# A change to a kernel

A Trainium2 kernel in raw Bass. Each change is traced through the code before it is run; then its result is given, and at the end why.

## The inputs

From the reference program:

~~~python
D_MODEL = 1024
BATCH = 1
SEQ = 256
DEPTH = 1
POOL_WINDOWS = (2, 4, 8, 16)
POOL_GROUPS = 4
POOL_GROUP_DIM = 128
POOL_WIDTH = POOL_GROUPS * POOL_GROUP_DIM
ATTN_HEADS = 8
ATTN_HEAD_DIM = 128
ATTN_WIDTH = ATTN_HEADS * ATTN_HEAD_DIM
KV_DIM = ATTN_HEAD_DIM
IDX_HEADS = 4
IDX_DIM = 64
TOPK_MAX = 256
Q_BLOCK = 128
N_BUCKETS = 32
MAX_DISTANCE = 128
N_MEM = 256
MEM_HEADS = 4
MEM_HEAD_DIM = 128
MEM_WIDTH = MEM_HEADS * MEM_HEAD_DIM
D_FF = -(-8 * D_MODEL // (3 * 256)) * 256
EPS = 1e-6
IN_SPLITS = (POOL_WIDTH, ATTN_WIDTH, KV_DIM, KV_DIM, IDX_HEADS * IDX_DIM, IDX_DIM, IDX_HEADS, D_MODEL, D_MODEL)
IN_WIDTH = sum(IN_SPLITS)
DEPTH_2 = 2
N_A_LAYERS = DEPTH_2 // 2
N_B_LAYERS = DEPTH_2 - N_A_LAYERS
DN_ALPHA = (2.0 * DEPTH_2) ** 0.25
DN_BETA = (8.0 * DEPTH_2) ** -0.25
LN_EPS = 1e-5
FFN_DIM = int(math.ceil(8 * D_MODEL / 3 / 256)) * 256
SGU_HIDDEN = 4 * D_MODEL
SGU_HALF = SGU_HIDDEN // 2
SGU_GROUPS = 8
SGU_GROUP_DIM = SGU_HALF // SGU_GROUPS
def setup_inputs(seed=0):
    out = dict(first_inputs(seed))
    for name, value in second_inputs(seed + 1).items():
        if name != "x":
            out[name + "_2"] = value
    return out
def setup_inputs(seed=0):
    import zlib
    import numpy as np
    out = dict(_drawn_inputs(seed))
    spreads = {}
    factors = {'norm_mix_post': 3.62,
     'pool_scale': 3.472,
     'norm_mem_pre': 4.209,
     'norm_mem_kv': 2.9,
     'norm_mem_post': 4.056,
     'norm_ffn_pre': 3.812,
     'norm_ffn_post': 16.072,
     'rel_table_2': 4.115,
     'sgu_ln_g_2': 8.0,
     'sgu_ln_b_2': 51.23,
     'sgu_b_s_2': 4.786,
     'cmp_b1_2': 24.293}
    for name, (base, spread) in spreads.items():
        noise = np.random.default_rng([zlib.crc32(name.encode()), seed]).standard_normal(out[name].shape)
        drawn = base * np.exp(spread * noise) if base else spread * noise
        out[name] = jnp.asarray(drawn.astype(out[name].dtype))
    for name, factor in factors.items():
        out[name] = (out[name] * factor).astype(out[name].dtype)
    return out
~~~

## The kernel

This version passes the check below. Parts that the changes do not touch are left out, as marked.

~~~python
from contextlib import ExitStack
import numpy as np
import concourse.bass as bass
from concourse import mybir
F32 = mybir.dt.float32
F32R = mybir.dt.float32r
I32 = mybir.dt.int32
ALU = mybir.AluOpType
ACT = mybir.ActivationFunctionType
AX_X = mybir.AxisListType.X
P = 128
D = 1024
S = 256
# ... lines 14 to 17 left out
HEADS1, HEADS2 = 8, 16
NCMP = 15
BIG_NEG = -1e30
TAKEN = -3e38
TOPK = S // 4
EPS1, EPS2 = 1e-6, 1e-5
ALPHA = 4.0 ** 0.25
UNIT = 2048
# ... lines 26 to 42 stand in the diff
        c[:, K_ICNT + 16 * g:K_ICNT + 16 * g + 16] = 1.0 / np.minimum(np.arange(16) + 1, 2 << g)
    for j in range(4):
        c[32 * j:32 * j + 32, K_BLK + j] = 1.0
    for tb in range(2):
        for n in range(NCMP):
            c[:, K_CMASK + 16 * tb + n] = (16 * n + 31 <= t + P * tb)
    return c
def build(nc, A, out):
    ctx = ExitStack()
    with ctx:
        def sb(name, shape, dt=F32):
            return ctx.enter_context(nc.sbuf_tensor(name, shape, dt))
# ... lines 55 to 70 left out
        con = sb("con", [P, K_END])
# ... lines 72 to 84 left out
        big = sb("big", [P, 16384])
# ... lines 86 to 92 stand in the diff
            if len(dims) == 2:
                return a.rearrange("p (a b) -> p a b", b=dims[1])
            if len(dims) == 3:
                return a.rearrange("p (a b c) -> p a b c", b=dims[1], c=dims[2])
            if len(dims) == 4:
                return a.rearrange("p (a b c d) -> p a b c d", b=dims[1], c=dims[2], d=dims[3])
# ... lines 99 to 107 stand in the diff
        prob1 = carve(9728, 3, 384)
# ... lines 109 to 117 left out
        selmask = carve(14920, 384)
# ... lines 119 to 128 left out
        ws = carve(12288, 8, P)
# ... lines 130 to 136 stand in the diff
        v2 = carve(9216, 2, 2, S)
# ... lines 138 to 146 left out
        cmp_gr = carve(13216, 2, 4, P)
        cmp_w2 = carve(14240, 2, 2, P)
        cmp_x = carve(14752, 2, 256)
        tmpf = tmp[:, :, :].rearrange("p a b -> p (a b)")
        cmp_p = tmpf[:, 0:1024].rearrange("p (x n) -> p x n", n=32)
        cmp_pT = tmpf[:, 1024:2048].rearrange("p (g t) -> p g t", g=4)
        ident_loaded = sem("ident_loaded")
        const_loaded = sem("const_loaded")
# ... lines 155 to 157 left out
        bias1_loaded = sem("bias1_loaded")
        bias2_loaded = sem("bias2_loaded")
# ... lines 160 to 210 left out
        def unit(w, k0, kt, c0, cols):
            s = len(unit_loads) % RING
            dst = raw[:, s, 0:kt * cols].rearrange("p (k c) -> p k c", k=kt)
# ... lines 214 to 288 left out
        def plan(key, bank, split=False, times=1, unit=None):
            use[key] = (bank, fills[bank])
            fills[bank] += times
            if unit is None:
                signal[key] = (bank_full[bank], signals[bank] + 1)
                signals[bank] += times
            else:
                signal[key] = (w_used, unit + 1)
            if split:
                plan_split(key, times)
        def plan_split(key, times=1):
# ... lines 300 to 328 left out
        plan("kv", 1, unit=first["kv"])
        for j, b in enumerate((2, 3, 4)):
            plan(("dots", j), b)
# ... lines 332 to 342 stand in the diff
        plan_chunks(lambda c, tb: ("pp", c, tb), (4, 0), first["pp"], 1)
        for h in range(HEADS1):
# ... lines 345 to 378 left out
        plan_st("ln2")
# ... lines 380 to 393 stand in the diff
        plan_ffn(3)
        plan("k2", 4, unit=first["k2"])
# ... lines 396 to 408 left out
        for i in range(HEADS2 // 2):
# ... lines 410 to 421 left out
        def bank(key):
            return ps[:, use[key][0], :]
        def full(key, i=0):
            s, n = signal[key]
            return s, n + i
        def read(key, i=0):
            b, n = use[key]
            return bank_read[b], n + 1 + i
        def is_full(key):
            return bank_full[use[key][0]], 1
        def is_read(key):
            return bank_read[use[key][0]], 1
# ... lines 434 to 461 left out
        def _(sp):
            for tb in range(2):
                sp.dma_start(res[:, tb, :], A["x"][0, tb * P:tb * P + P, :]).then_inc(x_loaded[tb], 16)
            sp.dma_start(ident, A["shape_consts"][:, K_ID:K_ID + P]).then_inc(ident_loaded, 16)
            def slot_free(u):
                sp.wait_ge(wlo_ready, u - 2)
            def load_up(n, i, half, u, s):
                slot_free(u)
                dst = raw[:, s, :].rearrange("p (k g c) -> p k g c", k=4, g=2)
                for g in range(2):
                    w = SWIGLU[n][g][512 * half:512 * half + 512, bass.ds(FC * i, FC)]
                    sp.dma_start(dst[:, :, g, :], w.rearrange("(k p) c -> p k c", p=P)).then_inc(raw_loaded[s], 16)
            def load_down(n, i, u, s):
                slot_free(u)
                dst = slot_view(s, 2)
                w = SWIGLU[n][2][bass.ds(FC * i, FC), :].rearrange("(k p) c -> p k c", p=P)
                for h in range(2):
                    sp.dma_start(dst[:, h:h + 1, :], w[:, h:h + 1, :]).then_inc(raw_loaded[s], 16)
# ... lines 480 to 487 left out
            while u < UNITS:
                if unit_loads[u] is not None:
                    if u >= RING:
                        slot_free(u)
                    for dst, src in unit_loads[u]:
                        sp.dma_start(dst, src).then_inc(raw_loaded[u % RING], 16)
                    if u == 1:
                        sp.dma_start(con[:, K_ID + P:], A["shape_consts"][:, K_ID + P:]).then_inc(const_loaded, 16)
# ... lines 496 to 514 left out
        def _(pe):
            def room(key):
                b, n = use[key]
                if n:
                    pe.wait_ge(bank_read[b], n)
# ... lines 520 to 546 left out
            def turn_st(name, src, tb, q):
# ... lines 548 to 553 left out
                mm.then_inc(*is_full(key))
# ... lines 555 to 562 left out
            def by_block(parts, st=None, src=None, ahead=None):
                for tb in range(2):
                    if st is not None:
                        transpose_st(st, src, tb)
                    for u, kt, cols, k0, outs, keys, start, stop in parts:
# ... lines 568 to 582 left out
                        elif stop and keys[0] != keys[1]:
                            mm.then_inc(*is_full(keys[0]))
# ... lines 585 to 587 left out
            def chunked(u0, chunks, kt, keys, k0=0, c0=0, st=None, src=None, tail=False, waits=None, ahead=None,
# ... lines 589 to 593 left out
                while n < len(todo):
# ... lines 595 to 611 left out
                    if last:
                        mms[0].then_inc(*is_full(keys(c, 0)))
# ... lines 614 to 621 left out
            pe.matmul(bank("rows"), table[:, :], con[:, K_HOT:K_HOT + 512], start=True,
                      stop=True).then_inc(*is_full("rows"))
            room("kidx")
            u = first["kidx"]
            features(u, [(0, bank("kidx")[:, 0:S])]).then_inc(*is_full("kidx"))
# ... lines 627 to 638 left out
            mms = tokens([x[:, :, P:2 * P] for x in w],
                         [bank("kv")[:, S + tb * P:S + tb * P + P] for tb in range(2)], KD, 0, True, True)
# ... lines 641 to 647 left out
            mm.then_inc(*is_full(("dots", 0)))
            for j in range(2):
                room(("dots", 1 + j))
                pe.matmul(bank(("dots", 1 + j)), qidx[:, j, P:2 * P], kidx[:, :, :].rearrange("p a b -> p (a b)"),
                          start=True, stop=True).then_inc(*is_full(("dots", 1 + j)))
            def feature_pairs(name, n, k0=0, st=None):
                for j in range(n):
                    key = (name, j)
# ... lines 656 to 673 stand in the diff
            for j in range(2):
                room(("pool", j))
                for g in (2 * j, 2 * j + 1):
                    src = (winA, winB)[g % 2]
                    mm = pe.matmul(bank(("pool", j))[:, (g % 2) * S:(g % 2 + 1) * S], poolw[:, g, :],
                                   src[:, g, 16:272], start=True, stop=True)
                mm.then_inc(*is_full(("pool", j)))
            chunked(first["gate"] + 4, 1, KD, lambda c, tb: ("gate", c, tb), c0=3)
# ... lines 682 to 684 left out
            for t in range(HEADS1 + 3):
                h = t
                if h < HEADS1:
                    if h == 0:
                        pe.wait_ge(*read(("q", 3)))
# ... lines 690 to 696 stand in the diff
                if 0 <= h < HEADS1:
                    room(("T1", h))
# ... lines 699 to 705 stand in the diff
                    room(("O1", h))
# ... lines 707 to 710 left out
                    pe.matmul(O[:, P:S], v1[:, 1, :], pT[:, S:S + P], start=False,
                              stop=True).then_inc(*is_full(("O1", h)))
# ... lines 713 to 717 left out
            chunked(first["out"], 1, KD, lambda c, tb: ("y", "mix", tb, c), st="merged", src=tmp,
# ... lines 719 to 726 left out
            for t in range(4 + 3):
                h = t
                if h < 4:
# ... lines 730 to 736 left out
                    mm.then_inc(*is_full(("Lm", h)))
                h = t - 2
                if 0 <= h < 4:
# ... lines 740 to 746 left out
                    mm.then_inc(*is_full(("Tm", h)))
                h = t - 3
                if 0 <= h < 4:
# ... lines 750 to 754 left out
                    mm.then_inc(*is_full(("Om", h)))
# ... lines 756 to 758 left out
            def swiglu(n, name=None, src=None, ahead=None):
# ... lines 760 to 763 left out
                def gate_up(i, base, j, between=None):
                    for half in range(2):
# ... lines 766 to 768 left out
                        for tb, key in enumerate(up):
# ... lines 770 to 775 left out
                            if half == 1 and tb == 0:
                                mm.then_inc(*is_full(up[0]))
# ... lines 778 to 780 left out
                def down_block(w, x_hi, x_lo, tb, start=False, end=False, ahead=None):
                    for h in range(2):
# ... lines 783 to 788 left out
                        if end and (tb, h) != (1, 1):
                            mm.then_inc(*is_full(ykeys[tb][h]))
# ... lines 791 to 800 left out
                def turn(i):
# ... lines 802 to 809 left out
                    mm.then_inc(*is_full(hid))
                def turn_last(tb):
# ... lines 812 to 816 left out
                    mm.then_inc(*is_full(key))
# ... lines 818 to 841 left out
                down_block(w_last, *last, 1, end=True, ahead=ahead).then_inc(w_used, 1)
# ... lines 843 to 846 left out
            for j in range(2):
# ... lines 848 to 850 left out
                mm.then_inc(*is_full(("wsT", j)))
            for j in range(2):
# ... lines 853 to 856 left out
                mm.then_inc(*is_full(("bs", j)))
            chunked(first["sgv"] + 2, 3, KD, lambda c, tb: ("sgv", c, tb), c0=1)
            def mix(j):
# ... lines 860 to 866 left out
                mm.then_inc(*is_full(key))
# ... lines 868 to 880 left out
                    ahead=lambda: turn_st("ln1", res, 0, 0))
# ... lines 882 to 888 stand in the diff
                features(first["cin", slot], [(0, bank(key)[:, 0:S]), (P, bank(key)[:, S:2 * S])]).then_inc(w_used, 1)
# ... lines 890 to 901 left out
            def cmp_turn(slot):
# ... lines 903 to 905 left out
                for f in range(2):
                    mm = pe.transpose(bank(key)[:, 64 * f:64 * f + 60], cmp_x[0:60, slot, f * P:f * P + P],
# ... lines 908 to 920 stand in the diff
            for f in range(2):
                mm = pe.matmul(bank("kc")[:, 0:P], cmp_w2[:, 0, f, :],
                               cmp_g[:, f, :, :].rearrange("p a b -> p (a b)"), start=f == 0, stop=f == 1)
            mm.then_inc(*is_full("kc"))
# ... lines 925 to 929 left out
            keys2("k2")
# ... lines 931 to 949 left out
            def scores2(i):
# ... lines 951 to 953 left out
                for tb, y in ((0, 0), (1, 1), (1, 0), (0, 1)):
# ... lines 955 to 958 left out
                    else:
                        o = bank(("L2a", i))[:, S * y:S * y + S]
# ... lines 961 to 967 stand in the diff
                        mm.then_inc(even_scored, 1)
                mm.then_inc(*is_full(("L2a", i)))
            def cmp_scores(a):
# ... lines 971 to 974 left out
                for h in range(8 * a, 8 * a + 8):
# ... lines 976 to 981 left out
                    if h % 8 >= 6:
                        mm.then_inc(*is_full(key))
            def cmp_turn_p(a):
                pe.wait_ge(cmp_p_ready, a + 1)
                room(("Tc", a))
                for g in (2 * a, 2 * a + 1):
                    for tb in range(2):
                        c = ((g % 2) * 2 + tb) * P
                        x = (g * 2 + tb) * 4
                        mm = pe.transpose(bank(("Tc", a))[:, c:c + P],
                                          cmp_p[:, x:x + 4, :].rearrange("p a b -> p (a b)"), ident)
                mm.then_inc(*is_full(("Tc", a)))
            def turn2(i):
                for h in (2 * i, 2 * i + 1):
                    pe.wait_ge(prob_ready, ATT0["nsa"] + h + 1)
                    pe.wait_ge(prob_end_ready, h + 1)
                    pr = prob2[:, h % 6, :]
# ... lines 999 to 1007 stand in the diff
                for h in (2 * i, 2 * i + 1):
# ... lines 1009 to 1015 stand in the diff
                room(key)
# ... lines 1017 to 1024 left out
                for br in range(2):
                    for y in range(2):
                        pe.matmul(O[y][:, 0:S], v2[:, 0, br, g * 64:g * 64 + 64],
                                  probT2[:, y, br * S:br * S + S], start=False, stop=False)
                pe.wait_ge(*read(("T2b", i)))
                for br in range(2):
# ... lines 1031 to 1033 left out
                mm.then_inc(*is_full(key))
# ... lines 1035 to 1041 left out
            mm.then_inc(*is_full("vc"))
# ... lines 1043 to 1047 left out
            mm.then_inc(*is_full("g2T"))
            pe.wait_ge(*read("k2"))
# ... lines 1050 to 1077 left out
        def _(act):
            nxt = [0]
            chain = [0]
            def link(ins):
                chain[0] += 1
                ins.then_inc(act_step, 1)
                act.wait_ge(act_step, chain[0])
            def split(u, s, q, n=UNIT):
# ... lines 1086 to 1088 left out
                act.copy(whi[:, s, 0:n], raw[:, s, 0:n]).then_inc(whi_ready, 1)
# ... lines 1090 to 1102 left out
            def square(name, src, tb, junk):
                c = SQ[name, tb]
                act.activation(junk, src, ACT.Square, accum_out=sumsq[:, c:c + 1]).then_inc(sumsq_ready, 1)
# ... lines 1106 to 1126 left out
            act.copy(gb[:, 0, 0:512], bank("rows")).then_inc(*is_read("rows"))
            act.wait_ge(*read("rows"))
            act.dma_start(bias_rows[:, :], gb[:, 0, 0:512]).then_inc(rows_stored, 16)
# ... lines 1130 to 1133 left out
            link(act.copy(kidx[0:64, 0, :], bank("kidx")[0:64, 0:S]))
            act.copy(kidx[64:128, 1, :], bank("kidx")[0:64, 0:S]).then_inc(*is_read("kidx"))
            act.wait_ge(*full("widx"))
            act.mul(widx[:, :, :], bank("widx")[:, 0:8].rearrange("p (a b) -> p a b", a=2),
                    1.0 / 16).then_inc(*is_read("widx"))
# ... lines 1139 to 1163 stand in the diff
                gate_out(1 + c)
# ... lines 1165 to 1174 left out
            for t in range(HEADS1 + 4):
                h = t - 4
                if 0 <= h < HEADS1:
                    act.wait_ge(*full(("O1", h)))
                    act.copy(st_hi[:, h, :], bank(("O1", h))[:, 0:S]).then_inc(hi_rounded, 1)
# ... lines 1180 to 1187 left out
                if 0 <= h < HEADS1:
                    act.wait_ge(*full(("T1", h)))
                    act.copy(probT1[:, h % 2, :], bank(("T1", h))[:, 0:384]).then_inc(*is_read(("T1", h)))
# ... lines 1191 to 1219 left out
            act.copy(km[:, 0:2, :].rearrange("p a b -> p (a b)"), bank(("km", 0))).then_inc(*is_read(("km", 0)))
# ... lines 1221 to 1223 left out
            act.copy(km[:, 2:4, :].rearrange("p a b -> p (a b)"), bank(("km", 1))).then_inc(*is_read(("km", 1)))
            beside(first["vm"])
            beside(first["vm"] + 1)
            for tb in range(2):
                act.wait_ge(*full(("vm", tb)))
                act.copy(vm[:, tb, :], bank(("vm", tb))).then_inc(*is_read(("vm", tb)))
# ... lines 1230 to 1236 left out
            for t in range(4 + 4):
                h = t - 4
                if 0 <= h < 4:
                    act.wait_ge(*full(("Om", h)))
                    act.copy(st_hi[:, 8 + h, :], bank(("Om", h))[:, 0:S]).then_inc(hi_rounded, 1)
# ... lines 1242 to 1249 left out
                if 0 <= h < 4:
                    act.wait_ge(*full(("Tm", h)))
                    act.copy(probTm[:, h % 2, :], bank(("Tm", h))).then_inc(*is_read(("Tm", h)))
# ... lines 1253 to 1257 left out
            def swiglu(n, name=None, between=None):
# ... lines 1259 to 1273 left out
                def hidden_out(i):
                    act.wait_ge(*full(("hid", n), i))
                    act.copy(hid_hi[:, :, :].rearrange("p a b -> p (a b)"), bank(("hid", n))).then_inc(hi_rounded, 1)
# ... lines 1277 to 1331 left out
            def um_round(n):
                j = SGU_ORDER[n]
                act.wait_ge(u_mixed, n + 1)
                act.copy(st_hi[:, 2 * j:2 * j + 2, :], zu[:, 2 * j:2 * j + 2, :]).then_inc(um_rounded, 1)
# ... lines 1336 to 1357 left out
            def kv_out(name):
                br = int(name[-1] == "w")
                act.wait_ge(*full(name))
                act.copy(v2[:, :, br, :], bank(name).rearrange("p (a b) -> p a b", a=2)).then_inc(*is_read(name))
            def keys_out(name):
                br = int(name[-1] == "w")
# ... lines 1364 to 1371 stand in the diff
            for name in ("v2", "v2w"):
                beside(first[name])
                kv_out(name)
            def cmp_in(slot):
                key = ("cin", slot)
                act.wait_ge(*full(key))
                src = bank(key).rearrange("p (a m r) -> p a m r", a=2, r=2)
                for half in range(2):
                    for par in range(2):
                        mm = act.copy(cmp_e[64 * par:64 * par + 64, half::2, :], src[64 * half:64 * half + 64, :, :, par])
# ... lines 1382 to 1384 left out
            def cmp_round(slot):
                act.wait_ge(cmp_f_ready, 2 * slot + 1)
                fh = st_hi[:, 8:12, :].rearrange("p a b -> p (a b)")[:, 0:960]
                act.copy(fh, cmp_f[:, :, :].rearrange("p a b -> p (a b)")).then_inc(hi_rounded, 1)
            def cmp_hidden(slot):
                key = ("cg", slot)
                act.wait_ge(*full(key))
                act.copy(cmp_x[0:60, slot, :], bank(key)[0:60, 0:256]).then_inc(*is_read(key))
            def cmp_gelu(slot):
# ... lines 1394 to 1396 left out
                for f in range(2):
                    mm = act.activation(cmp_g[:, f, :, 0:NCMP],
                                        bank(key)[:, 64 * f:64 * f + 60].rearrange("p (g n) -> p g n", g=4),
                                        ACT.Gelu, bias=vec[:, V_B1 + 2 * slot + f:V_B1 + 2 * slot + f + 1])
                mm.then_inc(*is_read(key))
# ... lines 1402 to 1409 stand in the diff
            cmp_hidden(0)
            beside(first["cin", 1])
# ... lines 1412 to 1419 stand in the diff
            beside(first["cw1", 1] + 1)
# ... lines 1421 to 1423 left out
            beside(first["k2"])
            keys_out("k2")
# ... lines 1426 to 1435 left out
            def exp2(i):
                def part(h, x):
                    b = h % 6
                    lo = (0, P, S, 2 * S)[x]
# ... lines 1440 to 1458 left out
            def turned2(i):
                for h in (2 * i, 2 * i + 1):
                    act.wait_ge(*full(("T2", h)))
                    act.copy(probT2[:, h % 2, :], bank(("T2", h))).then_inc(*is_read(("T2", h)))
            def heads_out(i):
                act.wait_ge(*full(("O2", i)))
                act.copy(st_hi[:, i, :], bank(("O2", i))[:, 0:S]).then_inc(hi_rounded, 1)
            beside(first["g2"])
            act.wait_ge(*full("g2"))
            act.copy(gateT2[0:48, :], bank("g2")[0:48, 0:S]).then_inc(*is_read("g2"))
# ... lines 1469 to 1503 left out
        def _(dve):
            nxt = [0]
            chain = [0]
            def link(ins):
                chain[0] += 1
                ins.then_inc(dve_step, 1)
                dve.wait_ge(dve_step, chain[0])
# ... lines 1511 to 1524 left out
            def st_out(name, tb, tiles=KD, k0=0, part=None):
                for q in range(tiles // 4):
# ... lines 1527 to 1530 left out
                    hi, lo = (x[:, k0 + 4 * q:k0 + 4 * q + 4, tb * P:tb * P + P] for x in (st_hi, st_lo))
# ... lines 1532 to 1545 left out
            def post_norm_rms(n, name, tb):
# ... lines 1547 to 1552 left out
                for (h, t), (_, r) in zip(halves(tmp, tb), halves(res, tb)):
                    dve.wait_ge(*read(("y", n, tb, h)))
                    dve.tensor_tensor(r, r, t, ALU.add).then_inc(res_ready, 1)
            def variance(name, tb, parts, eps):
                c = RS[name, tb]
                link(dve.bn_aggr(mv[:, tb, :], stats[:, tb, 0:6 * parts]))
                dve.tensor_scalar(meansq[:, c:c + 1], mv[:, tb, 1:2], eps, None, ALU.add).then_inc(var_ready, 1)
            def add_out(n, tb, h, halved):
# ... lines 1561 to 1563 left out
                dve.scalar_tensor_tensor(tmp[:, tb, 512 * h:512 * h + 512], res[:, tb, 512 * h:512 * h + 512], f * ALPHA,
                                         bank(key), ALU.mult, ALU.add).then_inc(*is_read(key))
# ... lines 1566 to 1571 left out
            def norm_out(n, tb):
# ... lines 1573 to 1578 left out
                for (h, t), (_, r) in zip(halves(tmp, tb), halves(res, tb)):
                    dve.scalar_tensor_tensor(r, t, y, gb[:, 1, 512 * h:512 * h + 512], ALU.mult,
                                             ALU.add).then_inc(res_ready, 1)
# ... lines 1582 to 1677 left out
            for t in range(HEADS1 + 4):
                if t < HEADS1:
                    b = t % 3
                    dve.wait_ge(*full(("L1", t)))
                    L = bank(("L1", t))
# ... lines 1683 to 1686 left out
                    dve.tensor_tensor_reduce(prob1[:, b, P:384], L[:, P:384], bias1[:, t, P:384], 1.0, -3e38,
                                             ALU.add, ALU.max, rowmax[:, b, 1:2]).then_inc(*is_read(("L1", t)))
# ... lines 1689 to 1701 left out
            def merge(c, tb):
# ... lines 1703 to 1709 left out
                dve.tensor_tensor(tmp[:, tb, 512 * c:512 * c + 512], gate[:, 0, tb, 512 * c:512 * c + 512],
                                  g, ALU.add).then_inc(xn_ready, 1)
# ... lines 1712 to 1774 left out
            def swiglu(n):
# ... lines 1776 to 1781 left out
                def hidden_last(tb):
                    key = ("hid_last", n, tb)
                    dve.wait_ge(hi_rounded, split_no[key] + 1)
                    hi, lo = (x[:, 8:10, tb * P:tb * P + P] for x in (st_hi, st_lo))
# ... lines 1786 to 1836 left out
            def um_mix(n):
# ... lines 1838 to 1841 left out
                dve.tensor_tensor(t.rearrange("p (a b) -> p a b", b=P), bank(key).rearrange("p (a b) -> p a b", b=P),
                                  view(bs_rows[:, j, 0:1], (0, 4), (1, P)), ALU.add).then_inc(*is_read(key))
# ... lines 1844 to 1847 left out
            def um_low(n):
                j = SGU_ORDER[n]
                dve.wait_ge(um_rounded, n + 1)
                hi, lo = (x[:, 2 * j:2 * j + 2, :] for x in (st_hi, st_lo))
                dve.tensor_tensor(lo, zu[:, 2 * j:2 * j + 2, :], hi.bitcast(F32), ALU.subtract).then_inc(um_ready, 1)
# ... lines 1853 to 1888 left out
            def cmp_in(slot):
# ... lines 1890 to 1892 left out
                dve.tensor_tensor(view(cmp_f[:, 0, 0:1], (60, 16), (15, 4), (1, 15)),
                                  view(e[:, 0, 0:1], (1, 16), (P, 4), (8, 15)),
                                  view(pe_vec, (1, 16), (0, 4), (0, 15)), ALU.add).then_inc(cmp_f_ready, 1)
# ... lines 1896 to 1907 left out
            for f in range(2):
                mm = dve.tensor_copy(cmp_gr[:, f, :, :].rearrange("p g (j n) -> p g j n", j=4),
                                     view(cmp_g[:, f, 0, 0:1], (32, 4), (0, 4), (1, 32)))
            mm.then_inc(cmp_gr_ready, 1)
            beside(first["k2"])
# ... lines 1913 to 1920 stand in the diff
            beside(first["g2"])
            beside(first["q2"])
            dve.wait_ge(*full("vc"))
            for j in range(4):
                mm = dve.tensor_scalar(vc[:, :, j, :], bank("vc")[:, 0:256].rearrange("p (g d) -> p g d", g=4),
                                       con[:, K_BLK + j:K_BLK + j + 1], None, ALU.mult)
            mm.then_inc(*is_read("vc"))
            def max2(i):
                if i >= 3:
                    dve.wait_ge(*full(("T2b", i - 3)))
                def part(h, tb, L):
                    b, n = h % 6, P * (tb + 1)
# ... lines 1933 to 1939 stand in the diff
                    dve.wait_ge(*full(("L2", h)))
# ... lines 1941 to 1944 left out
            def heads_out(i):
                key = ("O2", i)
                dve.wait_ge(hi_rounded, split_no[key] + 1)
                dve.tensor_tensor(st_lo[:, i, :], bank(key)[:, 0:S], st_hi[:, i, :].bitcast(F32),
                                  ALU.subtract).then_inc(*is_read(key))
            def cmp_in_exp(a):
                part = flat[:, 16 * a:16 * a + 16, 0:16]
                for y in range(2):
# ... lines 1953 to 1962 stand in the diff
                    mm.then_inc(*is_read(key))
                    dve.wait_ge(*read(key))
                link(dve.tensor_reduce(cmp_stat[:, 0, 16 * a:16 * a + 16], part, AX_X, ALU.max))
                dve.tensor_tensor(part, part, view(cmp_stat[:, 0, 16 * a:16 * a + 1], (1, 16), (0, 16)),
                                  ALU.subtract).then_inc(cmp_exp_in, 1)
            def cmp_sum(a):
                dve.wait_ge(cmp_exp_out, a + 1)
                x = slice(16 * a, 16 * a + 16)
                link(dve.tensor_reduce(cmp_stat[:, 1, x], flat[:, x, 0:16], AX_X, ALU.add))
                dve.reciprocal(cmp_stat[:, 2, x], cmp_stat[:, 1, x]).then_inc(cmp_sum_ready, 1)
            def factors2(i):
                for h in (2 * i, 2 * i + 1):
                    b = h % 6
                    dve.wait_ge(exp_ready, HEADS1 + h + 1)
# ... lines 1977 to 1998 left out
            factors2(2)
# ... lines 2000 to 2011 stand in the diff
                    upto(first["o2"] + 1)
                if i + 2 == HEADS2 // 2:
                    upto(first["o2"] + 2)
            heads_out(HEADS2 // 2 - 1)
# ... lines 2016 to 2024 left out
        def _(pool):
            chain = [0]
            def link(ins):
                chain[0] += 1
                ins.then_inc(pool_step, 1)
                pool.wait_ge(pool_step, chain[0])
# ... lines 2031 to 2053 left out
            def load_row(dst, row, signal):
                pool.dma_start(dst, bass.AP(row.tensor, row.offset, [[0, P], [1, row.shape[-1]]])).then_inc(signal, 16)
# ... lines 2056 to 2059 left out
            pool.dma_start(table[0:32, 0:HEADS1], A["rel_bias_table"]).then_inc(table_loaded, 16)
            pool.dma_start(table[0:32, HEADS1:HEADS1 + HEADS2], A["rel_table_2"]).then_inc(table_loaded, 16)
            pool.dma_start(poolw[:, :, :], A["pool_w"].rearrange("g c d -> c g d")).then_inc(poolw_loaded, 16)
            pool.memset(kidx[:, :, :], 0.0)
            pool.memset(upad[:, :, 0:16], 0.0).then_inc(zeros_ready, 1)
# ... lines 2065 to 2071 stand in the diff
            load_row(gb[:, 1, :], A["norm_mem_kv"], gb_loaded[1])
            pool.wait_ge(const_loaded, 32)
            for j in range(2):
                pool.wait_ge(*read(("u", j)))
            link(pool.tensor_tensor(winA[:, :, 1:272], upad[:, :, 1:272], upad[:, :, 0:271], ALU.add))
            link(pool.tensor_tensor(winB[:, 1:4, 3:272], winA[:, 1:4, 3:272], winA[:, 1:4, 1:270], ALU.add))
            link(pool.tensor_tensor(winA[:, 2:4, 7:272], winB[:, 2:4, 7:272], winB[:, 2:4, 3:268], ALU.add))
            link(pool.tensor_tensor(winB[:, 3, 15:272], winA[:, 3, 15:272], winA[:, 3, 7:264], ALU.add))
            for g in range(4):
                win = (winA, winB)[g % 2]
                link(pool.tensor_tensor(win[:, g, 16:32], win[:, g, 16:32],
                                        con[:, K_ICNT + 16 * g:K_ICNT + 16 * g + 16], ALU.mult))
                link(pool.tensor_scalar(win[:, g, 32:272], win[:, g, 32:272], 1.0 / (2 << g), None, ALU.mult))
                mm = pool.tensor_tensor(win[:, g, 16:272], win[:, g, 16:272], upad[:, g, 16:272], ALU.subtract)
                if g < 3:
# ... lines 2087 to 2097 stand in the diff
            pool.wait_ge(*read(("O1", HEADS1 - 1)))
# ... lines 2099 to 2137 left out
            load_norm(1)
# ... lines 2139 to 2146 stand in the diff
                for dup in range(2):
# ... lines 2148 to 2152 left out
            layer_norm(("ffn", 3), first["k2"])
            load_norm(4)
            flat = cmp_p[:, :, :]
            def cmp_weights(a):
# ... lines 2157 to 2160 left out
                fac = view(cmp_stat[:, 2, 16 * a:16 * a + 1], (8, 2), (4, 2), (1, 4))
# ... lines 2162 to 2207 left out
~~~

## The check

Each version is built for the chip and then run in the instruction-level simulator with its race detector on. The run must end, and the outputs must be finite and agree with the reference within bounds. A version can fail by a data race, a semaphore race, a deadlock, NaN or inf, wrong values, a read of memory that it has not written, or a refusal by the build. The simulator fills memory that was never written with NaN and refuses most reads of bytes that still belong to an earlier tile.

## Change 1, to the kernel above

~~~diff
--- before.py
+++ after.py
@@ -26,17 +26,16 @@
 RING = 3
 C_POOL, C_Q, C_K, C_QI, C_KI, C_GATE = 0, 512, 1536, 1792, 2048, 2116
 V_PSCALE, V_B1, V_PE, V_BS, V_END = 0, 4, 8, 40, 48
-K_ID, K_HOT, K_TRI, K_ICNT, K_BLK, K_CMASK, K_REV, K_END = 0, 128, 640, 896, 960, 964, 996, 1124
+K_ID, K_HOT, K_TRI, K_ICNT, K_BLK, K_CMASK, K_END = 0, 128, 640, 896, 960, 964, 996
 def shape_constants():
     c = np.zeros((P, K_END), np.float32)
     c[:, K_ID:K_ID + P] = np.eye(P)
-    c[:, K_REV:K_REV + P] = np.eye(P)[::-1]
     dist = np.arange(S)
     nf = np.maximum(dist, 1).astype(np.float32)
     large = 16 + (np.log(nf / np.float32(16)) / np.float32(np.log(8.0)) * np.float32(16)).astype(np.int32)
     bucket = np.where(dist < 16, dist, np.minimum(large, 31))
     for j in range(2 * S):
-        c[bucket[S - 1 - j] if j < S else 32, K_HOT + j] = 1.0
+        c[bucket[j - P + 1] if 0 <= j - P + 1 < S else 32, K_HOT + j] = 1.0
     t = np.arange(P)
     c[:, K_TRI + P:K_TRI + 2 * P] = np.where(t[None, :] <= t[:, None], 0.0, BIG_NEG)
     for g in range(4):
@@ -86,7 +85,6 @@
         ps = ctx.enter_context(nc.psum_tensor("ps", [P, 8, 512], F32))
         bias_rows = nc.dram_tensor("bias_rows", [P, 512], F32)
         ident = con[:, K_ID:K_ID + P]
-        reverse = con[:, K_REV:K_REV + P]
         def carve(start, *dims):
             n = int(np.prod(dims))
             a = big[:, start:start + n]
@@ -99,9 +97,12 @@
             return a
         def view(ap, *dims):
             return bass.AP(ap.tensor, ap.offset, [list(ap.ap[0])] + [list(d) for d in dims])
+        def backward(ap):
+            n = ap.shape[-1]
+            last = ap[:, n - 1:n]
+            return bass.AP(last.tensor, last.offset, [list(last.ap[0]), [-1, n]])
         bias1 = carve(0, HEADS1, 384)
         gate = carve(3072, 2, 2, D)
-        shifted1 = carve(5120, HEADS1, S)
         q1 = carve(7168, HEADS1, S)
         k1 = carve(9216, S)
         v1 = carve(9472, 2, P)
@@ -130,7 +131,6 @@
         wsT = carve(13312, 8, P)
         bs_rows = carve(14336, 8, P)
         bias2 = carve(0, HEADS2, S)
-        shifted2 = carve(4096, HEADS2, S)
         q2 = carve(4096, HEADS2 // 2, S)
         k2 = carve(6144, 4, 2, S)
         probT2 = carve(8192, 2, 512)
@@ -332,11 +332,7 @@
         for j, b in enumerate((5, 0, 1, 5)):
             plan(("q", j), b, unit=first["q"] + j)
         for j in range(2):
-            plan(("rev1", j), 6 + j)
-        for j in range(2):
             plan(("u", j), j, unit=first["u"] + j)
-        for j in range(2):
-            plan(("rev1", 2 + j), 6 + j)
         for j in range(2):
             plan(("pool", j), 6 + j, split=True)
         plan_chunks(lambda c, tb: ("gate", 1 + c, tb), (4, 0, 2), first["gate"], 2)
@@ -380,14 +376,10 @@
         for j, name in enumerate(("v2", "v2w")):
             plan(name, 2 + j, unit=first[name])
         plan(("cin", 0), 4, unit=first["cin", 0])
-        for j in range(4):
-            plan(("rev2", j), (6, 7, 2, 3)[j])
         plan_split(("cf", 0))
         plan(("cg", 0), 0, unit=first["cw1", 0] + 1)
         plan(("cin", 1), 4, unit=first["cin", 1])
         plan(("cgT", 0), 1)
-        for j in range(4, 8):
-            plan(("rev2", j), (6, 7, 2, 3)[j - 4])
         plan_split(("cf", 1))
         plan("kc", 5)
         plan(("cg", 1), 0, unit=first["cw1", 1] + 1)
@@ -656,18 +648,8 @@
                     room(key)
                     features(first[name] + j, [(0, bank(key)[:, 0:S]), (P, bank(key)[:, S:2 * S])],
                              k0, st if j == 0 else None).then_inc(w_used, 1)
-            def reverse_rows(name, shifted, j):
-                key = (name, j)
-                room(key)
-                pe.matmul(bank(key), reverse, shifted[:, 2 * j:2 * j + 2, :].rearrange("p a b -> p (a b)"),
-                          start=True, stop=True).then_inc(*is_full(key))
             feature_pairs("q", 4)
-            pe.wait_ge(bias1_loaded, 16)
-            reverse_rows("rev1", shifted1, 0)
-            reverse_rows("rev1", shifted1, 1)
             feature_pairs("u", 2)
-            reverse_rows("rev1", shifted1, 2)
-            reverse_rows("rev1", shifted1, 3)
             chunked(first["gate"], 2, KD, lambda c, tb: ("gate", c, tb), c0=1)
             pe.wait_ge(pooled, 1)
             pe.wait_ge(poolw_loaded, 16)
@@ -690,7 +672,7 @@
                         pe.wait_ge(*read("kv"))
                     room(("L1", h))
                     L = bank(("L1", h))
-                    pe.matmul(L[:, 0:P], q1[:, h, 0:P], k1[:, 0:P], start=True, stop=True)
+                    pe.matmul(L[:, 0:P], q1[:, h, 0:P], k1[:, P:S], start=True, stop=True)
                     pe.matmul(L[:, P:3 * P], q1[:, h, P:S], k1[:, :], start=True,
                               stop=True).then_inc(*is_full(("L1", h)))
                 h = t - 2
@@ -699,7 +681,8 @@
                     pe.wait_ge(prob_ready, ATT0["self"] + h + 1)
                     T, pr = bank(("T1", h)), prob1[:, h % 3, :]
                     for c in range(3):
-                        mm = pe.transpose(T[:, c * P:c * P + P], pr[:, c * P:c * P + P], ident)
+                        x = (0, 2 * P, P)[c]
+                        mm = pe.transpose(T[:, c * P:c * P + P], backward(pr[:, x:x + P]), ident)
                     mm.then_inc(*is_full(("T1", h)))
                 h = t - 3
                 if 0 <= h < HEADS1:
@@ -882,7 +865,6 @@
             swiglu(2, "ln1", res, ahead=lambda: turn_st("ln2", res, 0, 0))
             by_block([(first[name], KD, 256, 0, [bank(name)[:, tb * S:tb * S + S] for tb in range(2)], [name, name],
                        True, True) for name in ("v2", "v2w")], st="ln2", src=res)
-            pe.wait_ge(bias2_loaded, 16)
             def cmp_in(slot):
                 key = ("cin", slot)
                 room(key)
@@ -908,13 +890,9 @@
                                       ident[0:60, 0:60])
                 mm.then_inc(*is_full(key))
             cmp_in(0)
-            for j in range(4):
-                reverse_rows("rev2", shifted2, j)
             cmp_hidden(0)
             cmp_in(1)
             cmp_turn(0)
-            for j in range(4, 8):
-                reverse_rows("rev2", shifted2, j)
             pe.wait_ge(cmp_w2_loaded, 64)
             pe.wait_ge(*read(("cgT", 0)))
             room("kc")
@@ -961,7 +939,7 @@
                         if y:
                             pe.wait_ge(even_scored, i + 1)
                     mm = pe.matmul(o.rearrange("p (a b) -> p a b", a=2), q2[r:r + 64, i, tb * P:tb * P + P],
-                                   k2[r:r + 64, i // 2, :, 0:n], start=True, stop=True)
+                                   k2[r:r + 64, i // 2, :, S - n:S], start=True, stop=True)
                     if tb:
                         mm.then_inc(*is_full(("L2", h)))
                     elif y == 0:
@@ -999,9 +977,9 @@
                     room(("T2", h))
                     T = bank(("T2", h))
                     for br in range(2):
-                        pe.transpose(T[:, 2 * br * P:2 * br * P + P], pr[:, br * P:br * P + P], ident)
-                        mm = pe.transpose(T[:, (2 * br + 1) * P:(2 * br + 2) * P], pr[:, S + br * S:S + br * S + P],
-                                          ident)
+                        pe.transpose(T[:, 2 * br * P:2 * br * P + P], backward(pr[:, br * P:br * P + P]), ident)
+                        mm = pe.transpose(T[:, (2 * br + 1) * P:(2 * br + 2) * P],
+                                          backward(pr[:, S + br * S + P:S + br * S + S]), ident)
                     mm.then_inc(*is_full(("T2", h)))
                 key = ("T2b", i)
                 room(key)
@@ -1009,7 +987,7 @@
                     pr = prob2[:, h % 6, :]
                     T = bank(key)[:, S * (h % 2):S * (h % 2) + S]
                     for br in range(2):
-                        mm = pe.transpose(T[:, br * P:br * P + P], pr[:, S + br * S + P:S + br * S + S], ident)
+                        mm = pe.transpose(T[:, br * P:br * P + P], backward(pr[:, S + br * S:S + br * S + P]), ident)
                 mm.then_inc(*is_full(key))
             def values2(i):
                 key, g = ("O2", i), i // 2
@@ -1139,25 +1117,18 @@
             beside(first["qidx"])
             beside(first["kv"])
             act.wait_ge(*full("kv"))
-            link(act.copy(k1[:, :], bank("kv")[:, 0:S]))
+            link(act.copy(k1[:, :], backward(bank("kv")[:, 0:S])))
             act.copy(v1[:, :, :].rearrange("p a b -> p (a b)"), bank("kv")[:, S:2 * S]).then_inc(*is_read("kv"))
             for j in range(4):
                 beside(first["q"] + j)
                 act.wait_ge(*full(("q", j)))
                 act.mul(q1[:, 2 * j:2 * j + 2, :].rearrange("p a b -> p (a b)"), bank(("q", j)),
                         float(P) ** -0.5).then_inc(*is_read(("q", j)))
-            def bias_out(key, dst):
-                act.wait_ge(*full(key))
-                act.copy(dst, bank(key).rearrange("p (a b) -> p a b", a=2)).then_inc(*is_read(key))
-            for j in range(2):
-                bias_out(("rev1", j), bias1[:, 2 * j:2 * j + 2, P:384])
             for j in range(2):
                 beside(first["u"] + j)
                 act.wait_ge(*full(("u", j)))
                 act.copy(upad[:, 2 * j:2 * j + 2, 16:272],
                          bank(("u", j)).rearrange("p (a b) -> p a b", a=2)).then_inc(*is_read(("u", j)))
-            for j in range(2, 4):
-                bias_out(("rev1", j), bias1[:, 2 * j:2 * j + 2, P:384])
             for c in range(3):
                 beside(first["gate"] + 2 * c)
                 beside(first["gate"] + 2 * c + 1)
@@ -1364,8 +1335,9 @@
                 act.wait_ge(*full(name))
                 for x in range(2):
                     for y in range(2):
+                        end = bank(name)[64 * y:64 * y + 64, S - 1:S]
                         mm = act.copy(k2[64 * x:64 * x + 64, y::2, br, :],
-                                      bank(name)[64 * y:64 * y + 64, :].rearrange("p (a b) -> p a b", a=2))
+                                      bass.AP(end.tensor, end.offset, [list(end.ap[0]), [S, 2], [-1, S]]))
                         if (x, y) != (1, 1):
                             link(mm)
                 mm.then_inc(*is_read(name))
@@ -1402,8 +1374,6 @@
             beside(first["cin", 0])
             cmp_in(0)
             cmp_round(0)
-            for j in range(4):
-                bias_out(("rev2", j), bias2[:, 2 * j:2 * j + 2, :])
             beside(first["cw1", 0])
             beside(first["cw1", 0] + 1)
             warm_up(ACT.Gelu)
@@ -1412,8 +1382,6 @@
             cmp_in(1)
             cmp_gelu(0)
             cmp_round(1)
-            for j in range(4, 8):
-                bias_out(("rev2", j), bias2[:, 2 * j:2 * j + 2, :])
             act.wait_ge(*full("kc"))
             act.copy(kc[:, :, :].rearrange("p a b -> p (a b)"), bank("kc")[:, 0:P]).then_inc(*is_read("kc"))
             beside(first["cw1", 1])
@@ -1913,8 +1881,7 @@
             st_out("ln3", 0, k0=8)
             st_out("ln3", 1, k0=8)
             beside(first["k2w"])
-            for j in range(4, 8):
-                dve.wait_ge(*read(("rev2", j)))
+            dve.wait_ge(bias2_loaded, 16)
             flat = cmp_p[:, :, :]
             link(dve.memset(flat[:, :, 0:16], BIG_NEG))
             link(dve.memset(flat[:, :, 16:32], 0.0))
@@ -1933,7 +1900,7 @@
                     for br in range(2):
                         lo = S * tb + n * br
                         mm = dve.tensor_tensor_reduce(prob2[:, b, lo:lo + n], L[:, n * br:n * br + n],
-                                                      bias2[:, h, S - n:S], -1.0, 3e38, ALU.add, ALU.min,
+                                                      bias2[:, h, 0:n], -1.0, 3e38, ALU.add, ALU.min,
                                                       rowmax[:, b, 2 * tb + br:2 * tb + br + 1])
                     return mm
                 for h in (2 * i + 1, 2 * i):
@@ -1953,10 +1920,11 @@
                     key = ("Lc", a, y)
                     dve.wait_ge(*full(key))
                     for tb in range(2):
-                        n, c0 = ((7, P + 31), (NCMP, 31))[tb]
+                        n = (7, NCMP)[tb]
+                        c0 = 16 * n - 16
                         mm = dve.tensor_tensor(view(flat[:, 16 * a + 4 * tb + y, 0:1], (256, 2), (64, 2), (1, n)),
                                                view(bank(key)[:, 32 * tb:32 * tb + 1], (64, 2), (16, 2), (1, n)),
-                                               view(bias2[:, 8 * a + y, c0:c0 + 1], (4 * S, 2), (2 * S, 2), (16, n)),
+                                               view(bias2[:, 8 * a + y, c0:c0 + 1], (4 * S, 2), (2 * S, 2), (-16, n)),
                                                ALU.add)
                         if tb == 0:
                             link(mm)
@@ -2000,12 +1968,12 @@
             max2(3)
             cmp_in_exp(1)
             for i in range(1, HEADS2 // 2):
+                heads_out(i - 1)
                 turned2(i)
                 if i + 3 < HEADS2 // 2:
                     max2(i + 3)
                 if i == 1:
                     cmp_sum(1)
-                heads_out(i - 1)
                 if i + 2 < HEADS2 // 2:
                     factors2(i + 2)
                 if i + 3 == HEADS2 // 2:
@@ -2065,7 +2033,7 @@
             for tb in range(2):
                 rms_root("mix", tb)
             pool.wait_ge(rows_stored, 16)
-            pool.dma_start(shifted1[:, :, :], bass.AP(bias_rows, 0, [[1, P], [512, HEADS1], [1, S]]))\
+            pool.dma_start(bias1[:, :, P:384], bass.AP(bias_rows, 0, [[1, P], [512, HEADS1], [1, S]]))\
                 .then_inc(bias1_loaded, 16)
             load_row(gb[:, 0, :], A["norm_mix_post"], gb_loaded[0])
             prenorm_done("mix")
@@ -2087,11 +2055,10 @@
                     link(mm)
             mm.then_inc(pooled, 1)
             pool.wait_ge(selected, 1)
-            for j in range(4):
-                pool.wait_ge(*read(("rev1", j)))
-            for lo, src, n in ((0, S, P), (P, P, S)):
+            pool.wait_ge(bias1_loaded, 16)
+            for lo, src, n in ((0, P, P), (P, P, S)):
                 mm = pool.tensor_tensor(bias1[:, :, lo:lo + n], bias1[:, :, src:src + n],
-                                        view(selmask[:, lo:lo + 1], (0, HEADS1), (1, n)), ALU.add)
+                                        view(selmask[:, lo + n - 1:lo + n], (0, HEADS1), (-1, n)), ALU.add)
                 if lo == 0:
                     link(mm)
             mm.then_inc(bias_masked, 1)
@@ -2139,8 +2106,8 @@
             for tb in range(2):
                 var_root("zv", tb)
             pool.wait_ge(um_ready, 8)
-            pool.dma_start(shifted2[:, :, :], bass.AP(bias_rows, HEADS1 * 512,
-                                                      [[1, P], [512, HEADS2], [1, S]])).then_inc(bias2_loaded, 16)
+            pool.dma_start(bias2[:, :, :], bass.AP(bias_rows, HEADS1 * 512,
+                                                   [[1, P], [512, HEADS2], [1, S]])).then_inc(bias2_loaded, 16)
             layer_norm("sgu", first["ffn", 2])
             load_norm(2)
             for slot in range(2):
~~~

### Trace

1. Inventory, in diff order.
- Constants: `K_REV` goes, `K_END` becomes 996, and `K_HOT` columns now hold distance `j - P + 1`.
- `reverse`, `shifted1` and `shifted2` go. `backward` is new.
- Plans: the four `rev1` fills (banks 6, 7) and eight `rev2` fills (banks 6, 7, 2, 3) go.
- PE: `reverse_rows` and its waits on `bias1_loaded` and `bias2_loaded` go. The tb=0 key slices move, and T1, T2 and T2b transposes read backward.
- ACT: `k1` and `k2` are written backward, and `bias_out` goes.
- DVE: waits on `bias2_loaded`, new `bias2` slices, `heads_out(i - 1)` moved up.
- Pool: DMAs go straight to `bias1` and `bias2`, and the mask add reads `selmask` backward.

2. Distances. DMA gives `bias[p, j] = rows[p + j]`, so distance is p+j-127. For tb=1, query 128+p against reversed key 255-j has distance p+j-127. For tb=0, query p against key 127-j has the same value. Values outside 0..255 pick table row 32, as the old masked columns did. The largest index is 127+255 = 382, below the 512 stride. For p=0, j=0 the distance is -127, masked: query 128 against key 255. For p=127, j=255 it is 255, the last bucket. The table agrees.

3. Layer 1 scores. `k1[:, x]` now holds key 255-x. tb=0 needs keys 127..0, which is x = 128..255, and the matmul uses `k1[:, P:S]`. tb=1 uses all of `k1`. The kv bank is read by ACT with step -1 starting at column 255, which stays inside columns 0..255. The output of the copy is SBUF.

4. Layer 1 bias and mask. The DMA fills `bias1[:, :, P:384]`. The first Pool op has lo=0, src=P, n=P, so tb=0 gets j=0..127 as step 2 needs. Its mask starts at `selmask[:, 127:128]` and steps down to 0. The second has lo=P, n=S and starts at 383, ending at 128. Does the second op's in-place write catch the first op's read of P:2P? `if lo == 0: link(mm)` waits between them. Before either, `pool.wait_ge(bias1_loaded, 16)` closes the DMA read. The removed `read(("rev1", j))` waits guarded writes that no longer exist.

5. T1. Block c=0 is backward of 0:P, keys 0..127. For c=1 the code takes x=2P: columns 383..256 are positions 255..128, hence keys 0..127. For c=2 it takes x=P: columns 255..128 are positions 127..0, keys 128..255. `v1` is still forward, so the products match.

6. Is a backward operand legal on PE? The AP keeps dim 0 from the slice and has one free dim [-1, 128], last element in range. The Trainium skill's TensorE page even allows negative column steps for fast weight load. `prob1` is a plain `carve` of F32 `big`, so rebuilding an AP from the tensor loses no dtype there. The line defining `prob2` is left out, but it is transposed against the same F32 `ident`.

7. Layer 2 keys. The ACT source starts at column 255 with [S,2], [-1,S]: 255..0 and then 511..256. Its shape [64, 2, 256] matches `k2[..., y::2, br, :]`. Scores use `S - n:S`: n=128 gives keys 127..0 and n=256 gives everything. DVE takes `bias2[:, h, 0:n]`, matching step 2 for both blocks.

8. T2 and T2b. tb=0 reads each br*P block backward. For tb=1, keys 0..127 sit at positions 255..128, and `backward(pr[S + br * S + P:S + br * S + S])` reads them. T2b takes the other half, keys 128..255. With br=1: T2 reads 767..640 and T2b reads 639..512, inside the 256..511 and 512..767 layout written as `S * tb + n * br`.

9. Compressed scores. Block n ends at key 16n+31. For tb=1 the column is 255-31-16n = 224-16n; c0 = 16*15-16 = 224, last column 0. For tb=0 it is 127-31-16n = 96-16n; c0 = 96, last 0. Both stay in the head's row. `dve.wait_ge(bias2_loaded, 16)` precedes these reads and those of `max2`.

10. Destination reuse. Does the layer 1 DMA now land early on live data in words 0..3071? Visible neighbours are `gate` at 3072, `q1` at 7168, `k1` at 9216, `prob1` at 9728. None overlap. Several carves are left out, so an unseen user cannot be excluded. For layer 2, words 0..4095 are filled after `um_ready` reaches 8, when each `um_low` has finished with `zu`; the mixes that feed them are done too. `q2` and `k2` begin at 4096 and 6144, so they no longer share space with a staging copy. The unseen carves again limit this check.

11. Banks. The removed fills leave through `plan`, which computes both fill and signal counts, and the matching PE fills and ACT reads are all removed: four and eight. Pool outputs and later users of 2, 3, 6, 7 therefore wait for the preceding real user. No visible `read(("rev..."))` remains.

12. The moved `heads_out(i - 1)`. Can DVE now hold itself up? At i=1 it waits for ACT's rounding of O2 0. That needs `values2(0)`, which needs T2b 0 read, done by the DVE's earlier `turned2(0)`. In a middle trip, i=4, O2 3 needs T2b 3, read in the previous trip. At i=7, O2 6 needs T2b 6, read at trip 6. `max2(i + 3)` now follows. A cycle would arise if ACT ran `exp2(i + 3)` before `heads_out(i - 1)`, or if PE needed that max first. ACT's and PE's main loops are left out. ACT's `turned2` overwrites `probT2` after only `full(("T2", h))`, which suggests that `values2(i - 1)` precedes `turn2(i)` on PE. That leaves no printed cycle, though ACT's order stays unseen.

13. Constants. `con` is sized by `K_END`, and the load takes `K_ID + P:`, so the narrower table is consistent. `const_loaded` still covers ICNT and BLK.

14. Weighing. All index algebra closes, and each new DMA reader has a wait. The riskiest new access is the direct DMA into `bias1` and `bias2`, closed for readers by the waits on `bias1_loaded` and `bias2_loaded`. The main residual risk is the DVE reorder against the unseen ACT order, followed by an unseen tenant of the low words. The forecast is that it passes.

Verdict before the run: it passes the check (chance of passing: 75 in 100).

### Result

The version was refused by the build.

~~~text
AssertionError: matmul: the stationary operand (lhsT) lowers to [[16384, 128], [-1, 128]], whose free dimension has a negative step; the compiler back end reads the stationary operand back to front, so lhsT cannot be reversed (the compiler back end: "RHS AP cannot have negative stride")
  line 2172, in kernel: build(nc, A, out)
  line 506, in build: @block.tensor
  line 685, in _: mm = pe.transpose(T[:, c * P:c * P + P], backward(pr[:, x:x + P]), ident)
~~~

## Trying a fix

The message refuses the first T1 transpose. Its input is the stationary operand, and `backward(pr[:, x:x + P])` lowers to `[[16384, 128], [-1, 128]]`: pitch of `big`, 128 partitions, 128 columns stepped by -1. Change 1 set this off by storing `k1` backward, so that the transposes had to restore key order. The T2 and T2b transposes make the same slip. A repair has to flip outside the stationary side. Reversing `ident`, the moving side, would flip queries, not keys. So keys and probabilities stay forward, and the bias is flipped. Layer 2 reads `bias2` backward in `max2`. The layer 1 reader for tb=0 is left out, so Pool flips `bias1` while masking, through `0:P` because the two later blocks trade places. Direct DMAs stay, without reverse matmuls or staging.

~~~diff
--- before.py
+++ after.py
@@ -673,5 +673,5 @@
                     room(("L1", h))
                     L = bank(("L1", h))
-                    pe.matmul(L[:, 0:P], q1[:, h, 0:P], k1[:, P:S], start=True, stop=True)
+                    pe.matmul(L[:, 0:P], q1[:, h, 0:P], k1[:, 0:P], start=True, stop=True)
                     pe.matmul(L[:, P:3 * P], q1[:, h, P:S], k1[:, :], start=True,
                               stop=True).then_inc(*is_full(("L1", h)))
@@ -682,6 +682,5 @@
                     T, pr = bank(("T1", h)), prob1[:, h % 3, :]
                     for c in range(3):
-                        x = (0, 2 * P, P)[c]
-                        mm = pe.transpose(T[:, c * P:c * P + P], backward(pr[:, x:x + P]), ident)
+                        mm = pe.transpose(T[:, c * P:c * P + P], pr[:, c * P:c * P + P], ident)
                     mm.then_inc(*is_full(("T1", h)))
                 h = t - 3
@@ -940,5 +939,5 @@
                             pe.wait_ge(even_scored, i + 1)
                     mm = pe.matmul(o.rearrange("p (a b) -> p a b", a=2), q2[r:r + 64, i, tb * P:tb * P + P],
-                                   k2[r:r + 64, i // 2, :, S - n:S], start=True, stop=True)
+                                   k2[r:r + 64, i // 2, :, 0:n], start=True, stop=True)
                     if tb:
                         mm.then_inc(*is_full(("L2", h)))
@@ -978,7 +977,7 @@
                     T = bank(("T2", h))
                     for br in range(2):
-                        pe.transpose(T[:, 2 * br * P:2 * br * P + P], backward(pr[:, br * P:br * P + P]), ident)
-                        mm = pe.transpose(T[:, (2 * br + 1) * P:(2 * br + 2) * P],
-                                          backward(pr[:, S + br * S + P:S + br * S + S]), ident)
+                        pe.transpose(T[:, 2 * br * P:2 * br * P + P], pr[:, br * P:br * P + P], ident)
+                        mm = pe.transpose(T[:, (2 * br + 1) * P:(2 * br + 2) * P], pr[:, S + br * S:S + br * S + P],
+                                          ident)
                     mm.then_inc(*is_full(("T2", h)))
                 key = ("T2b", i)
@@ -988,5 +987,5 @@
                     T = bank(key)[:, S * (h % 2):S * (h % 2) + S]
                     for br in range(2):
-                        mm = pe.transpose(T[:, br * P:br * P + P], backward(pr[:, S + br * S:S + br * S + P]), ident)
+                        mm = pe.transpose(T[:, br * P:br * P + P], pr[:, S + br * S + P:S + br * S + S], ident)
                 mm.then_inc(*is_full(key))
             def values2(i):
@@ -1118,5 +1117,5 @@
             beside(first["kv"])
             act.wait_ge(*full("kv"))
-            link(act.copy(k1[:, :], backward(bank("kv")[:, 0:S])))
+            link(act.copy(k1[:, :], bank("kv")[:, 0:S]))
             act.copy(v1[:, :, :].rearrange("p a b -> p (a b)"), bank("kv")[:, S:2 * S]).then_inc(*is_read("kv"))
             for j in range(4):
@@ -1336,7 +1335,6 @@
                 for x in range(2):
                     for y in range(2):
-                        end = bank(name)[64 * y:64 * y + 64, S - 1:S]
                         mm = act.copy(k2[64 * x:64 * x + 64, y::2, br, :],
-                                      bass.AP(end.tensor, end.offset, [list(end.ap[0]), [S, 2], [-1, S]]))
+                                      bank(name)[64 * y:64 * y + 64, :].rearrange("p (a b) -> p a b", a=2))
                         if (x, y) != (1, 1):
                             link(mm)
@@ -1901,5 +1899,5 @@
                         lo = S * tb + n * br
                         mm = dve.tensor_tensor_reduce(prob2[:, b, lo:lo + n], L[:, n * br:n * br + n],
-                                                      bias2[:, h, 0:n], -1.0, 3e38, ALU.add, ALU.min,
+                                                      backward(bias2[:, h, 0:n]), -1.0, 3e38, ALU.add, ALU.min,
                                                       rowmax[:, b, 2 * tb + br:2 * tb + br + 1])
                     return mm
@@ -2057,9 +2055,12 @@
             pool.wait_ge(selected, 1)
             pool.wait_ge(bias1_loaded, 16)
-            for lo, src, n in ((0, P, P), (P, P, S)):
-                mm = pool.tensor_tensor(bias1[:, :, lo:lo + n], bias1[:, :, src:src + n],
-                                        view(selmask[:, lo + n - 1:lo + n], (0, HEADS1), (-1, n)), ALU.add)
-                if lo == 0:
-                    link(mm)
+            def flipped(x):
+                return view(bias1[:, 0, x + P - 1:x + P], (384, HEADS1), (-1, P))
+            def masks(x):
+                return view(selmask[:, x:x + 1], (0, HEADS1), (1, P))
+            link(pool.tensor_copy(bias1[:, :, 0:P], flipped(P)))
+            link(pool.tensor_tensor(bias1[:, :, P:S], flipped(S), masks(P), ALU.add))
+            link(pool.tensor_tensor(bias1[:, :, S:384], bias1[:, :, 0:P], masks(S), ALU.add))
+            mm = pool.tensor_tensor(bias1[:, :, 0:P], bias1[:, :, 0:P], masks(0), ALU.add)
             mm.then_inc(bias_masked, 1)
             pool.wait_ge(*read(("O1", HEADS1 - 1)))
~~~

No printed stationary operand keeps a negative step. The four Pool instructions never flip a block onto itself, and `link` orders each before the next, so every old block is read before it is overwritten. The new risks are negative steps in a Pool copy and in a DVE input. The refused build may also have hidden an earlier tenant of the low words, or a cycle from the moved `heads_out`; both rest on left-out lines and keep the odds moderate. Chance of passing: 70 in 100.

The patched version passed the check.

The run confirms that forward transposes and backward bias reads pass the check; the patched version was not run on a chip. The patch cures the fault. It gives up the reversed `k1` and `k2`, and Pool flips and masks `bias1` in four instructions, one copy and three adds, where change 1 masked it in two. The reverse matmuls and staging copies stay gone. The forecast's doubts about early tenants and `heads_out` rested on left-out lines.

## Why change 1 failed

The builder asserts that a stationary operand has no negative step in its free dimension. The rule comes from the message. The Trainium skill's TensorE page gives a transpose as `out = in.T @ identity`, so the data is the stationary operand and `ident` streams. Before the change these lines gave plain forward slices, and the matmul with `reverse` flipped partitions through its own stationary matrix, so no operand needed a negative step.

On a chip. The build refuses this version, so no program exists and nothing reaches a chip.

The trace in hindsight. Step 6 went wrong. It asked whether a backward operand is legal on PE, then leaned on "The Trainium skill's TensorE page even allows negative column steps for fast weight load". That range is a condition for a speed mode; it was taken as a statement that any stationary operand may be reversed. The step also did not say which role the operand plays, so three kinds of call (T1, T2, T2b) rested on an unestablished permission.

The index checks in steps 2 to 5 and 7 to 9 recount correctly: 382 as the largest offset, 224 and 96 as block starts, 767..640 and 639..512 for T2 and T2b. They could not reveal a refusal. Step 14 named the direct DMAs as the riskiest access, although the patched version still loads both `bias1` and `bias2` directly. Its other worry, the moved `heads_out(i - 1)`, also stands in the patched version, which passed.

To carry over. When a change reverses an operand of a TensorE matmul or transpose, first decide whether it is the stationary one (a transpose's data is), and do not give that one a negative free step. A page's range for a speed mode is no proof that the builder accepts the pattern.
